# A change to a kernel

A Trainium2 kernel in raw Bass. Each change is traced through the code before it is run; then its result is given, and at the end why.

## The inputs

From the reference program:

~~~python
D_MODEL = 1024
BATCH = 1
SEQ = 256
DEPTH = 1
ML_HEADS = 4
ML_DQK = 128
ML_DV = 128
ML_W = ML_HEADS * ML_DQK
ML_CHUNK = 64
ML_CONV = 4
NSA_QH = 8
NSA_KVH = 2
NSA_DH = 64
NSA_GROUP = NSA_QH // NSA_KVH
NSA_W = NSA_QH * NSA_DH
NSA_KV_W = NSA_KVH * NSA_DH
CMP_BLOCK = 32
CMP_STRIDE = 16
CMP_HIDDEN = 256
SEL_BLOCK = 64
SEL_TOPN = 8
SEL_FORCE_BONUS = 1e4
WINDOW = 512
Q_BLOCK = 128
MEM_LEN = 256
MEM_HEADS = 4
MEM_DH = 128
MEM_W = MEM_HEADS * MEM_DH
N_EXPERTS = 32
TOP_K = 4
D_FF = D_MODEL
SWIGLU_ALPHA = 1.702
SWIGLU_LIMIT = 7.0
MOE_BLOCK = 256
N_BRANCH = 3
ROPE_THETA = 10000.0
EPS = 1e-6
NEG = -1e30
IN_SPLITS = (ML_W, ML_W, ML_HEADS * ML_DV, ML_HEADS * ML_DV, ML_HEADS, ML_HEADS,
             NSA_W, NSA_KV_W, NSA_KV_W, NSA_KV_W, NSA_KV_W, NSA_KV_W, NSA_KV_W, NSA_QH * 3,
             MEM_W, N_BRANCH * D_MODEL)
D_IN = sum(IN_SPLITS)
kernel_name = "hybrid_mlstm_nsa_memxattn_moe_block"
~~~

The reference program's inputs, by name, type and shape:

~~~text
x: float32 [1, 256, 1024]
mem: float32 [1, 256, 1024]
g_mix: float32 [1, 1024]
w_in: float32 [1, 1024, 6944]
ml_conv_w: float32 [1, 4, 1024]
ml_conv_b: float32 [1, 1024]
ml_b_i: float32 [1, 4]
ml_b_f: float32 [1, 4]
ml_g_out: float32 [1, 4, 128]
nsa_g_q: float32 [1, 64]
nsa_g_k: float32 [1, 3, 64]
cmp_pos_k: float32 [1, 32, 64]
cmp_w1_k: float32 [1, 32, 64, 256]
cmp_b1_k: float32 [1, 256]
cmp_w2_k: float32 [1, 256, 64]
cmp_pos_v: float32 [1, 32, 64]
cmp_w1_v: float32 [1, 32, 64, 256]
cmp_b1_v: float32 [1, 256]
cmp_w2_v: float32 [1, 256, 64]
g_mem: float32 [1, 1024]
w_mem_kv: float32 [1, 1024, 1024]
mem_g_q: float32 [1, 128]
mem_g_k: float32 [1, 128]
w_br_ml: float32 [1, 512, 1024]
w_br_nsa: float32 [1, 512, 1024]
w_br_mem: float32 [1, 512, 1024]
w_out: float32 [1, 1024, 1024]
g_ffn: float32 [1, 1024]
w_router: float32 [1, 1024, 32]
b_router: float32 [1, 32]
w_gu: float32 [1, 32, 1024, 2048]
b_gu: float32 [1, 32, 2048]
w_down: float32 [1, 32, 1024, 1024]
b_down: float32 [1, 32, 1024]
~~~

## The kernel

This version passes the check below. Parts that the changes do not touch are left out, as marked.

~~~python
from contextlib import ExitStack
import numpy as np
import concourse.bass as bass
from concourse import mybir
F32 = mybir.dt.float32
I32 = mybir.dt.int32
ALU = mybir.AluOpType
ACT = mybir.ActivationFunctionType
AX = mybir.AxisListType
P = 128
D = 1024
SEQ = 256
NT = SEQ // P
KT = D // P
# ... lines 15 to 21 left out
NE, TOPK = 32, 4
SLOT_TOK = 32
ITEMS = NE + SEQ * TOPK // SLOT_TOK
PAIRS = ITEMS // 2
PAD_AT = 27
SEATS = [0, 1, 16, 8, 24, 12, 20, 28, 4, 22, 26, 6, 30, 10, 18, 14, 2, 3, 27, 5, 11, 19, 13, 21, 29, 23, 7, 25, 9, 15, 17, 31]
assert sorted(SEATS) == list(range(NE))
AT_ORDER, AT_PACK, AT_LAST = NE, 2 * NE, 2 * NE + PAIRS
# ... lines 30 to 74 left out
TAIL = ["lT", "lg", "rank", "first", "rT", "it", "itw"]
# ... lines 76 to 82 left out
        at = [x for x in X1 + TAIL if x != "wo11"].index(name)
# ... lines 84 to 87 left out
def const_table():
    parts, at = {}, 0
    cols = []
    def add(name, a):
        nonlocal at
        full = np.zeros((P, a.shape[1]), np.float32)
        full[:a.shape[0]] = a
        parts[name] = (at, a.shape[1])
# ... lines 96 to 101 stand in the diff
    add("strict", (p[:, None] < p[None, :]).astype(np.float32))
    ends = np.arange(NCMP) * CMP_STRIDE + CMP_BLOCK - 1
    ok = np.stack([ends[None, :] <= (p + P * i)[:, None] for i in range(NT)], 1)
    add("cmp01", ok.astype(np.float32).reshape(P, -1))
    add("cmpadd", np.where(ok, np.float32(0), np.float32(NEG)).astype(np.float32).reshape(P, -1))
    half = DH // 2
    inv = np.power(10000.0, (-np.arange(half, dtype=np.float32) / np.float32(half)).astype(np.float64))
    inv = inv.astype(np.float32)
    def rope(pos):
        ang = (pos.astype(np.float32)[:, None] * inv[None, :]).astype(np.float64)
        return np.cos(ang).astype(np.float32), np.sin(ang).astype(np.float32)
    for i in range(NT):
        c, s = rope(p + P * i)
        add(f"cos{i}", c)
        add(f"sin{i}", s)
# ... lines 117 to 134 stand in the diff
    add("ones", np.ones((P, P), np.float32))
# ... lines 136 to 142 stand in the diff
def hybrid_layer(nc, A, const, out):
    with ExitStack() as ctx:
        def sb(name, *shape, dt=F32):
            return ctx.enter_context(nc.sbuf_tensor(name, list(shape), dt))
        sems = {}
        def S(name):
            if name not in sems:
                sems[name] = ctx.enter_context(nc.semaphore(name))
# ... lines 151 to 161 stand in the diff
            where[name] = mem[:, a:a + n]
            a += n
        sp_, qk, vo, mT, cp, nqr, bg0, bg1 = [where[x] for x in ("sp_", "qk", "vo", "mT", "cp", "nqr", "bg0", "bg1")]
        kcv, vcol, bcg, st, cst, gcol = [where[x] for x in ("kcv", "vcol", "bcg", "st", "cst", "gcol")]
        qk = qk.rearrange("p (j t) -> p j t", j=8)
        ring = where["ring"].rearrange("p (s n) -> p s n", n=SLOT)
        slots_at = [LOOP_SP + SLOT * (n + 1) for n in range(10)] + [LOOP_SP, SLOT_LAST]
        slot = [mem[:, a:a + SLOT] for a in slots_at]
        uT = where["uT"].rearrange("p (k t) -> p k t", k=KT)
        x_sb = where["x_sb"].rearrange("p (i d) -> p i d", i=NT)
        nkv = where["nkv"].rearrange("p (i n) -> p i n", i=NT)
# ... lines 173 to 180 stand in the diff
        w_it = sb("w_it", P, NT, ITEMS)
        idx = sb("idx", 1, AT_LAST + 1, dt=I32)
        banks = [ctx.enter_context(nc.psum_tensor(f"bank{i}", [P, 512], F32)) for i in range(NB)]
        bank_full = [S(f"bank_full{i}") for i in range(NB)]
        bank_free = [S(f"bank_free{i}") for i in range(NB)]
# ... lines 186 to 192 stand in the diff
            eng.wait_ge(bank_full[BANK[job]], TURN[job] + 1)
        def read(ins, job):
            return ins.then_inc(bank_free[BANK[job]], 1)
        def was_read(eng, job):
            eng.wait_ge(bank_free[BANK[job]], TURN[job] + 1)
        def mid(ap, n):
            return ap.unsqueeze(1).to_broadcast([ap.shape[0], n, ap.shape[1]])
        def last(ap, n):
            return ap.unsqueeze(2).to_broadcast([ap.shape[0], ap.shape[1], n])
        ident = C("ident")
# ... lines 203 to 205 left out
        memT = mT[:, :].rearrange("p (k t) -> p k t", k=KT)
        mergedT = mT[:, :].rearrange("p (k t) -> p k t", k=KT)
        mkv = sc[:, :].rearrange("p (i d) -> p i d", i=NT)
        pre = cp[:, :].rearrange("p (j t) -> p j t", j=8)
        x2 = sc[:, :].rearrange("p (i d) -> p i d", i=NT)
# ... lines 211 to 214 left out
        vec = bg0[0:VROWS, 0:P]
        gvec = bg0[0:8, 384:512]
        wgw = bg0[:, 128:384].rearrange("p (k n) -> p k n", k=KT)
# ... lines 218 to 238 left out
        Pm = [sp_[:, 800 * b:800 * b + 512].rearrange("p (i m) -> p i m", i=NT) for b in range(2)]
        PTm = [sp_[:, 1600 + 1024 * b:1600 + 1024 * b + 512].rearrange("p (m t) -> p m t", m=2) for b in range(2)]
        gws = sp_[:, 1312:1312 + SEQ]
        sqA = sp_[:, 1600:2624].rearrange("p (i n) -> p i n", i=NT)
        sqB = sp_[:, 2624:3648].rearrange("p (i n) -> p i n", i=NT)
        Dt = sp_[:, 0:384]
        wd = [sp_[:, 384:768], sp_[:, 768:1152]]
        num = sp_[:, 1152:2184].rearrange("p (h i e) -> p h i e", h=4, i=NT)
        hml = sp_[:, 2184:3208].rearrange("p (i h e) -> p i h e", i=NT, h=4)
        Sn = [sp_[:, 800 * b:800 * b + 798] for b in range(2)]
        PTn = [sp_[:, 1600 + 1024 * b:2624 + 1024 * b] for b in range(2)]
        g_q, g_k = bcg[:, 0:64], bcg[:, 64:256]
        g_ml, g_mq, g_mk = bg1[:, 1280:1792], bg1[:, 1792:1920], bg1[:, 1920:2048]
        b_r = bcg[:, 256:288]
        r_f, r_B, r_g, r_M, r_nm = (rows[:, 256 * n:256 * n + 256] for n in range(5))
        Gm = sp_[:, 0:128].rearrange("p (i g n) -> p i g n", i=NT, g=2)
        Gw = sp_[:, 128:384].rearrange("p (i g n) -> p i g n", i=NT, g=2)
        STs = sp_[:, 384:640]
        xgT = sp_[:, 640:1152].rearrange("p (c n) -> p c n", c=KT)
        gt, ut, sg, actT = [sp_[:, 1152 + 256 * n:1408 + 256 * n] for n in range(4)]
        y_sb = mq[:, 0:1024]
        brow = [mq[:, 1024 + 512 * row:1536 + 512 * row] for row in range(2)]
        brow_in = (S("brow_even"), S("brow_odd"))
        lg = route[:, 0:64].rearrange("p (i e) -> p i e", i=NT)
        top = route[:, 64:80].rearrange("p (i e) -> p i e", i=NT)
        sel = route[:, 80:144].rearrange("p (i e) -> p i e", i=NT)
# ... lines 265 to 271 stand in the diff
        place = route[0:32, 282:283]
        seat = route[0:32, 284:285]
        Eit = route[0:32, 288:288 + ITEMS]
        Ait = route[0:32, 352:352 + ITEMS]
        cntc = route[0:32, 416:416 + SEQ // SLOT_TOK - 1]
        keyrow = route[0:32, 424:424 + NE]
        over = route[0:32, 456:456 + NE]
        Hs = route[0:32, 488:488 + NE]
        AA = route[0:32, 520:521 + 2 * NE]
        few = route[0:32, 896:896 + PAIRS]
        pairs = route[0:32, 936:937]
        total = route[0:32, 938:939]
        pad = route[0:32, 940:941]
        starts = route[0:32, 616:616 + 2 * NE]
        picked = route[0:32, 680:680 + 2 * NE].rearrange("p (a n) -> p a n", a=2)
        ends = route[0:32, 746:748]
        first, end = ends[:, 0:1], ends[:, 1:2]
        before = route[0:1, 752:752 + NE]
        nlast = route[0:1, 786:787]
        packs = route[0:1, 792:792 + ITEMS].rearrange("p (j g) -> p j g", g=2)
        packed = route[0:1, 856:856 + PAIRS]
        squares = sp_[:, 1152:2176]
        lTs = sp_[:, 640:640 + SEQ]
        ACC = [[banks[2 * i + h] for h in range(2)] for i in range(NT)]
        BG, BX, BH = banks[4], banks[5], [banks[6], banks[7]]
        out_t = out[0].rearrange("(i p) d -> p i d", p=P)
        w_in = A["w_in"][0]
        w_mkv = A["w_mem_kv"][0]
        w_gu, b_gu, w_dn = A["w_gu"][0], A["b_gu"][0], A["w_down"][0]
        block = ctx.enter_context(nc.Block())
        def slot_no(q, odd):
            return q if not odd else NSLOT + q if q < 4 else 6 + q
        def load_chunk(sp, e, q, odd):
            if q < 4:
                n, src = 2, w_gu[e].rearrange("(p c) n -> p c n", p=P)[:, 2 * q:2 * q + 2, :]
            else:
                n, src = 2, w_dn[e].rearrange("(c p two) n -> p c (two n)", p=P, two=2)[:, 2 * (q - 4):2 * (q - 4) + 2, :]
            n_slot = slot_no(q, odd)
            sp.dma_start(slot[n_slot].rearrange("p (c n) -> p c n", c=n), src).then_inc(w_full[n_slot], 16)
# ... lines 311 to 320 left out
        def _(sp):
            for i in range(NT):
                sp.dma_start(memn[:, i, :], A["mem"][0][P * i:P * i + P, :]).then_inc(mem_in[i], 16)
            def cols(a, c0, n=512):
                return a[:, c0:c0 + n].rearrange("(c p) n -> p c n", p=P)
            src = {
                "mk": cols(w_mkv, 0), "mv": cols(w_mkv, 512), "mq": cols(w_in, C_MQ),
                "qk0": cols(w_in, 0), "qk1": cols(w_in, 512), "v": cols(w_in, C_V), "o": cols(w_in, C_O),
                "nq": cols(w_in, C_NQ), "nkv": cols(w_in, C_NKV), "kcvc": cols(w_in, C_KCVC, 256),
                "w1k": A["cmp_w1_k"][0].rearrange("(m l) d f -> (l d) m f", l=2),
                "w1v": A["cmp_w1_v"][0].rearrange("(m l) d f -> (l d) m f", l=2),
                "wbm": cols(A["w_br_mem"][0], 0, D), "wbl": cols(A["w_br_ml"][0], 0, D),
                "wbn": cols(A["w_br_nsa"][0], 0, D),
                "wo0": cols(A["w_out"][0], 0), "wo1": cols(A["w_out"][0], 512),
            }
            for b, name in enumerate(("bgl", "bgn", "bgm")):
                for h in range(2):
                    src[f"{name}{h}"] = cols(w_in, C_BR + D * b + 512 * h)
            def everywhere(dst, a):
                sp.dma_start(dst, a.partition_broadcast(P)).then_inc(S("bc_in"), 16)
            for n, (name, _) in enumerate(CHUNKS):
# ... lines 342 to 344 left out
                dst = ring[:, n % NSLOT, 0:s.shape[1] * s.shape[2]].rearrange("p (c n) -> p c n", c=s.shape[1])
                if n == 0:
# ... lines 347 to 350 left out
                    for i in range(NT):
                        sp.dma_start(x_sb[:, i, :], A["x"][0][P * i:P * i + P, :]).then_inc(S(f"x_in{i}"), 16)
                    sp.wait_ge(w_full[0], 16)
                    continue
                sp.dma_start(dst, s).then_inc(w_full[n % NSLOT], 16)
# ... lines 356 to 363 stand in the diff
                    everywhere(g_q, A["nsa_g_q"][0])
                    everywhere(g_k, A["nsa_g_k"][0].rearrange("b d -> (b d)"))
                    everywhere(g_ml, A["ml_g_out"][0].rearrange("b d -> (b d)"))
                    everywhere(b_r, A["b_router"][0])
                if n == 5:
                    sp.dma_start(wgw[:, :, 0:8], w_in[:, C_IF:C_IF + 8].rearrange("(c p) n -> p c n", p=P)).then_inc(S("small_in"), 16)
                    sp.dma_start(wgw[:, :, 8:32], w_in[:, C_NG:C_NG + 24].rearrange("(c p) n -> p c n", p=P)).then_inc(S("small_in"), 16)
                    sp.dma_start(bif[:, 0:1], A["ml_b_i"].rearrange("a h -> h a")).then_inc(S("small_in"), 16)
                    sp.dma_start(bif[:, 1:2], A["ml_b_f"].rearrange("a h -> h a")).then_inc(S("small_in"), 16)
            sp.dma_start(wr, A["w_router"][0].rearrange("(c p) n -> p c n", p=P)).then_inc(S("wr_in"), 16)
            arrived(sp, "hv")
            load_chunk(sp, 1, 0, True)
            for q in (5, 0, 1):
                arrived(sp, ("bgn01", "bgn11", None, None, None, "pl11")[q])
                load_chunk(sp, 0, q, False)
            arrived(sp, "nv3")
            load_chunk(sp, 1, 1, True)
            arrived(sp, "pn11")
            load_chunk(sp, 0, 2, False)
# ... lines 383 to 388 stand in the diff
                arrived(sp, f"wo{q - 3}1")
# ... lines 390 to 429 stand in the diff
                sp.dma_start(out_t[:, 0, o:o + 512], x2[:, 0, o:o + 512]).then_inc(S("out_done"), 16)
            sp.wait_ge(S("out_done"), 16 * 2 * NT)
        @block.gpsimd
        def _(pool):
            powers = [0]
            def power(ap):
                powers[0] += 1
                pool.wait_ge(S("mean_ready"), powers[0])
                nc.gpsimd.tensor_tensor(ap, ap, C("mhalf")[0:ap.shape[0], 0:ap.shape[1]], ALU.pow).then_inc(S("rstd_done"), 1)
            pool.wait_ge(S("first_in"), 16)
            for c in range(8, 12):
                power(st[:, c:c + 1])
# ... lines 442 to 448 stand in the diff
                power(st[:, c:c + 8])
            power(st[:, 168:176])
            for c in range(144, 152, 2):
# ... lines 452 to 456 left out
        def _(pe):
            at = [0]
            def begin(job):
                assert JOBS[at[0]] == job, (job, JOBS[at[0]])
                at[0] += 1
                if TURN[job] >= 1:
                    pe.wait_ge(bank_free[BANK[job]], TURN[job])
                return banks[BANK[job]]
            def done(mm, job):
                mm.then_inc(bank_full[BANK[job]], 1)
# ... lines 467 to 470 left out
            def transposes(job, parts):
                b = begin(job)
                for o, a in parts:
                    mm = nc.tensor.transpose(b[0:a.shape[1], o:o + a.shape[0]], a, ident[0:a.shape[0], 0:a.shape[0]])
                done(mm, job)
            def tiles(a):
                return [a[:, k, :] for k in range(KT)]
# ... lines 478 to 486 left out
            pe.wait_ge(S("first_in"), 16)
# ... lines 488 to 515 left out
            pe.wait_ge(S("cst_in"), 32)
# ... lines 517 to 682 left out
            def nsa_scores(h0):
                j, g = h0 // 2, h0 // GROUP
                two = (0, 1)
                late, early = [], []
# ... lines 687 to 780 left out
            def wo(hh, i):
                w = slot3(f"wo{hh}", KT, 512)
                b = begin(f"wo{hh}{i}")
                for k in range(KT):
                    pe.wait_ge(S("merged"), 5 + k // 2)
                    mm = nc.tensor.matmul(b[:, :], mg[k][:, P * i:P * i + P], w[:, k, :], start=k == 0, stop=k == KT - 1)
                done(mm, f"wo{hh}{i}")
# ... lines 788 to 799 left out
            b = begin("lT")
            for k in range(KT):
# ... lines 802 to 804 left out
                mm = nc.tensor.matmul(b[32 * g:32 * g + 32, 0:SEQ], wr[:, k, :], uT[:, k, :], start=k < 4, stop=k >= 4)
            done(mm, "lT")
            was_read(pe, "lT")
            b = begin("lg")
            for i in range(NT):
                mm = nc.tensor.matmul(b[:, NE * i:NE * i + NE], lTs[:, P * i:P * i + P], C("sum4"), start=True, stop=True)
            done(mm, "lg")
            for name in ("pn00", "pn01", "pn10", "pn11", "wo00", "wo01", "wo10", "wo11"):
                was_read(pe, name)
# ... lines 814 to 825 stand in the diff
            nc.tensor.matmul(b[:, NE:2 * NE], ones, sel[:, 0, :], start=True, stop=False)
            nc.tensor.matmul(b[:, NE:2 * NE], C("strict"), sel[:, 1, :], start=False, stop=True)
            for i in range(NT):
                nc.tensor.matmul(b[0:NE, 96:96 + NE], ones[:, 0:NE], sel[:, i, :], start=i == 0, stop=i == NT - 1)
# ... lines 830 to 845 stand in the diff
                o = ITEMS * i
                nc.tensor.matmul(b[:, o:o + ITEMS], rTs[:, P * i:P * i + P], Eit, start=True, stop=False)
                nc.tensor.matmul(b[:, o:o + ITEMS], ones[0:NE, :], Ait, start=False, stop=True)
# ... lines 849 to 861 stand in the diff
            def gather(j, first):
                pe.wait_ge(S("G_ready"), j + 1)
                for half, b in ((0, BX), (1, BG)):
                    if half and not first:
                        pe.wait_ge(S("y_evac"), j * 2 - 1)
                    for c in range(4):
                        for t in range(NT):
                            o = P * (4 * half + c)
                            mm = nc.tensor.matmul(b[:, 64 * c:64 * c + 64], x2[:, t, o:o + P],
                                                  Gm[:, t].rearrange("p g n -> p (g n)"), start=t == 0, stop=t == NT - 1)
                    mm.then_inc(S("g_full"), 1)
            def scatter():
                for t in range(NT):
                    for hh in range(2):
                        mm = nc.tensor.matmul(ACC[t][hh][:, :], STs[:, P * t:P * t + P],
                                              y_sb[:, 512 * hh:512 * hh + 512], start=False, stop=False, skip_group_check=True)
                mm.then_inc(S("scattered"), 1)
            def last_scatter(pairs):
                for hh in range(2):
                    if hh == 0:
                        pe.wait_ge(S("y_evac"), pairs * 2)
                    else:
                        pe.wait_ge(S("last_y"), 1)
                    for t in range(NT):
# ... lines 886 to 894 stand in the diff
                    mm = nc.tensor.matmul(BH[n][p:p + 32, :], ones[p:p + 1, 0:32], brow[row][p:p + 1, :],
                                          start=False, stop=False, skip_group_check=True)
                mm.then_inc(S("brow_used"), 1)
            def trunk_turns(n_slot):
                return TRUNK_TURNS[n_slot] if n_slot < NSLOT else 0
            def landed(q, e, odd):
                n_slot = slot_no(q, odd)
                pe.wait_ge(w_full[n_slot], e * 8 + (8 if odd else 16 * (trunk_turns(n_slot) + 1)))
                return slot[n_slot]
            def up(q, e, n, odd):
                if q == 0:
                    pe.wait_ge(brow_in[odd], e * 32 + (32 if odd else 64))
                w = landed(q, e, odd).rearrange("p (c n) -> p c n", c=2)
                for c in range(2):
                    k = 2 * q + c
                    for s in range(4):
                        mm = nc.tensor.matmul(BH[n][32 * s:32 * s + 32, :], xgT[:, k, 32 * n:32 * n + 32],
                                              w[:, c, 512 * s:512 * s + 512], start=k == 0, stop=k == KT - 1,
                                              skip_group_check=True)
                mm.then_inc(S("gu_done"), 1)
            def turn(i, n, j):
                pe.wait_ge(S("act_ready"), i + 1)
                for two in range(2):
                    a = ut.rearrange("p (f two) -> p f two", two=2)[:, :, two]
                    mm = nc.tensor.transpose(BX[:, P * two:P * two + P], a, ident)
                if n == 1:
                    pe.wait_ge(S("Gw_ready"), j + 1)
                    for t in range(NT):
                        mm = nc.tensor.transpose(BX[:, 256 + P * t:256 + P * t + P], Gw[:, t].rearrange("p g n -> p (g n)"), ident)
                mm.then_inc(S("a_full"), 1)
            def down(e, odd):
                for d in range(2):
                    w = landed(4 + d, e, odd).rearrange("p (c n) -> p c n", c=4)
                    for c in range(2):
                        for two in range(2):
                            o = P * two + 32 * (2 * d + c)
                            for hh in range(2):
                                mm = nc.tensor.matmul(BG[64 * hh + 32 * two:64 * hh + 32 * two + 32, :], actT[:, o:o + 32],
                                                      w[:, 2 * c + two, 512 * hh:512 * hh + 512],
                                                      start=d + c == 0, stop=d + c == 2, skip_group_check=True)
                    mm.then_inc(S("down_done"), 1)
# ... lines 936 to 940 left out
            def pair(j, first=False):
                pack = pe.value_load(idx[0:1, bass.ds(j + AT_PACK, 1)], min_val=0, max_val=NE ** 3 - 1)
                left, right, before = pack & 31, (pack >> 5) & 31, pack >> 10
                i = j * 2
                if not first:
                    gather(j, False)
# ... lines 947 to 967 stand in the diff
                    pe.wait_ge(S("a_evac"), i)
                    either(before, lambda odd: down(before, odd))
# ... lines 970 to 983 stand in the diff
                either(right, right_late)
            pe.wait_ge(S("x2_ready"), 2)
            gather(0, True)
            pe.wait_ge(S("idx_ready"), 1)
            last_pair = pe.value_load(idx[0:1, AT_LAST:], min_val=NE // 2 - 1, max_val=PAIRS - 1)
            was_read(pe, "it")
            pair(0, first=True)
# ... lines 991 to 1003 stand in the diff
            def copy(job, dst, src):
# ... lines 1005 to 1011 stand in the diff
                                     accum_out=st[:, i:i + 1]).then_inc(S("sumsq"), 1)
                act.wait_ge(S("sumsq"), i + 1)
            for i in range(NT):
                act.wait_ge(S(f"x_in{i}"), 16)
                nc.scalar.activation(uT[:, 4:8, :].rearrange("p k t -> p (k t)"), x_sb[:, i, :], ACT.Square,
                                     accum_out=st[:, 2 + i:3 + i]).then_inc(S("sumsq"), 1)
                act.wait_ge(S("sumsq"), 3 + i)
            def copy_and_square(job, dst, sq):
                arrived(act, job)
                nc.scalar.activation(dst, bank(job)[:, :], ACT.Copy)
# ... lines 1022 to 1025 left out
            for i in range(NT):
                job, r = f"mk{i}", st[:, 8 + i:9 + i]
                arrived(act, job)
                nc.scalar.activation(mkv[:, i, 0:512], bank(job)[:, :], ACT.Copy, scale=r)
                read(nc.scalar.activation(sqA[:, i, :], bank(job)[:, :], ACT.Square, scale=r), job)
            for i in range(NT):
                job = f"mv{i}"
                arrived(act, job)
                read(nc.scalar.activation(mkv[:, i, 512:1024], bank(job)[:, :], ACT.Copy, scale=st[:, 8 + i:9 + i]), job)
            for i in range(NT):
                copy_and_square(f"mq{i}", mqn[:, i, :], sqB[:, i, :])
            arrived(act, "uT11")
            act.wait_ge(S("pad_zero"), 1)
            for n in range(4):
                copy(f"qk{n}", pre[:, 2 * n:2 * n + 2, 3:3 + SEQ],
# ... lines 1041 to 1112 left out
            nc.scalar.activation(sp_[:, 0:1024], hml.rearrange("p i h e -> p (i h e)"), ACT.Square).then_inc(S("h_sq"), 1)
# ... lines 1114 to 1155 left out
            def nsa_turned(h):
                if h >= 2:
                    arrived(act, f"nv{h // 2 - 1}")
                for br, job in enumerate((f"tA{h}", f"tB{h}")):
                    arrived(act, job)
                    nc.scalar.activation(PTn[h % 2][:, 384 * br:384 * br + 384], bank(job)[:, 0:384], ACT.Copy)
                    read(nc.scalar.activation(PTn[h % 2][0:NCMP, 768 + P * br:768 + P * br + P],
                                              bank(job)[0:NCMP, 384:512], ACT.Copy), job)
            nsa_exp(0)
            nsa_exp(1)
            for h in range(QH):
# ... lines 1167 to 1173 left out
                if h % 2 == 1:
                    copy(f"nv{h // 2}", hT_nsa[h // 2], bank(f"nv{h // 2}")[:, 0:256])
# ... lines 1176 to 1180 left out
            copy("lT", lTs, bank("lT")[:, 0:SEQ])
            act.wait_ge(S("lg_ready"), 1)
            for i in range(NT):
                ins = nc.scalar.activation(lg[:, i, :], lg[:, i, :], ACT.Exp, bias=st[:, 120 + i:121 + i])
            ins.then_inc(S("lg_exp"), 1)
            for i in range(NT):
# ... lines 1187 to 1193 stand in the diff
            def results(i, n, scattered=None, last=False):
                act.wait_ge(S("a_full"), i + 1)
                nc.scalar.activation(actT, BX[:, 0:256], ACT.Copy).then_inc(S("a_evac"), 1)
                if n == 1:
                    nc.scalar.activation(STs, BX[:, 256:512], ACT.Copy).then_inc(S("st_evac"), 1)
                if scattered is not None:
                    act.wait_ge(S("scattered"), scattered)
                act.wait_ge(S("down_done"), i * 2 + 2)
                ins = nc.scalar.activation(y_sb[64 * n:64 * n + 64, 0:512], BG[0:64, :], ACT.Copy)
                if not last:
                    ins = nc.scalar.activation(y_sb[64 * n:64 * n + 64, 512:1024], BG[64:P, :], ACT.Copy)
                ins.then_inc(S("y_evac"), 1)
            def pair(j, first=False):
                if not first:
                    results(j * 2 - 1, 1)
                gates(j * 2)
                results(j * 2, 0, None if first else j)
                gates(j * 2 + 1)
            act.wait_ge(S("idx_ready"), 1)
            last_pair = act.value_load(idx[0:1, AT_LAST:], min_val=NE // 2 - 1, max_val=PAIRS - 1)
            pair(0, first=True)
            with act.Fori(1, last_pair + 1) as j:
                pair(j)
            results(last_pair * 2 + 1, 1, last=True)
            for hh in range(2):
                act.wait_ge(S("sum_ready"), 2 * hh + 2)
                o = 512 * hh
                nc.scalar.activation(x2[:, 1, o:o + 512], ACC[1][hh][:, :], ACT.Copy).then_inc(S("out_low"), 1)
                act.wait_ge(S("out_low"), hh + 1)
                act.dma_start(out_t[:, 1, o:o + 512], x2[:, 1, o:o + 512]).then_inc(S("out_done"), 16)
        @block.vector
        def _(dve):
            V = nc.vector
            counts = {}
            def step(ins, name="dve"):
                counts[name] = counts.get(name, 0) + 1
                ins.then_inc(S(name), 1)
                dve.wait_ge(S(name), counts[name])
# ... lines 1232 to 1260 left out
            dve.wait_ge(S("cst_in"), 32)
# ... lines 1262 to 1483 left out
            for h in range(2):
                if h == 1:
                    x1_part(1, 1)
                for i in range(NT):
                    job = f"xT{i}{h}"
                    arrived(dve, job)
                    read(V.tensor_tensor(uT[:, 4 * h:4 * h + 4, P * i:P * i + P],
                                         bank(job)[:, :].rearrange("p (k t) -> p k t", k=4),
                                         last(vcol[:, 92 + 4 * h:96 + 4 * h], P), ALU.mult), job)
            for i in range(NT):
                dve.wait_ge(S("sumsq"), 5 + i)
                rstd(st[:, 12 + i:13 + i], st[:, 4 + i:5 + i], D)
            arrived(dve, "lg")
            for i in range(NT):
                ins = V.scalar_tensor_tensor(out=lg[:, i, :], in0=bank("lg")[:, NE * i:NE * i + NE], scalar=st[:, 12 + i:13 + i],
                                             in1=b_r, op0=ALU.mult, op1=ALU.add)
            step_read(ins, "lg")
            for i in range(NT):
                ins = V.max(top[:, i, :], lg[:, i, :])
            step(ins)
            for i in range(NT):
                V.tensor_scalar(sel[:, i, :], lg[:, i, :], top[:, i, TOPK - 1:TOPK], None, ALU.is_gt)
                ins = V.tensor_scalar(eqv[:, i, :], lg[:, i, :], top[:, i, TOPK - 1:TOPK], None, ALU.is_equal)
# ... lines 1507 to 1517 left out
            step(V.tensor_tensor(sel, sel, cum, ALU.add), "sel_ready")
            dve.wait_ge(S("lg_exp"), 1)
            wts = w_it[:, :, 0:NE]
# ... lines 1521 to 1527 stand in the diff
            step(V.tensor_copy(count, bank("rank")[0:NE, 64:65]))
            V.scalar_tensor_tensor(out=keyrow, in0=count_row, scalar=float(NE), in1=C("key")[0:NE, :], op0=ALU.mult, op1=ALU.add)
            V.tensor_scalar(cntc, C("full")[0:NE, :], count, None, ALU.is_lt)
            step(V.scalar_tensor_tensor(out=keycol, in0=count, scalar=float(NE), in1=C("keycol")[0:NE, :], op0=ALU.mult, op1=ALU.add))
            V.tensor_reduce(nit, cntc, AX.X, ALU.add)
            step(V.tensor_scalar(over, keyrow, keycol, None, ALU.is_gt))
            V.tensor_scalar(nit, nit, 1.0, None, ALU.add)
            step(V.tensor_reduce(place, over, AX.X, ALU.add))
            n32 = C("iota")[0:NE, 0:NE]
            step(V.scalar_tensor_tensor(out=over, in0=n32, scalar=place, in1=C("seat")[0:NE, :], op0=ALU.is_equal, op1=ALU.mult))
            step(V.tensor_reduce(seat, over, AX.X, ALU.add))
            V.tensor_scalar(AA[:, 0:NE], n32, seat, None, ALU.is_gt)
            step(V.tensor_scalar(AA[:, NE:2 * NE], n32, seat, None, ALU.is_ge), "seats_ready")
            rk = rank_it[:, :, 0:NE]
            step_read(V.scalar_tensor_tensor(out=rk, in0=bank("rank")[:, 0:64].rearrange("p (i e) -> p i e", i=2), scalar=-UNSEL,
                                             in1=sel, op0=ALU.add, op1=ALU.mult), "rank")
            step(V.tensor_scalar(rk, rk, UNSEL, None, ALU.add), "rank_ready")
            step(V.tensor_scalar(Hs, n32, seat, None, ALU.is_equal))
            arrived(dve, "first")
            step(V.tensor_copy(total, bank("first")[0:NE, 2 * NE:2 * NE + 1]))
            twos = C("iota")[0:NE, :].rearrange("p (k two) -> p k two", two=2)[:, :, 0]
# ... lines 1549 to 1551 left out
            step_read(V.scalar_tensor_tensor(out=starts, in0=C("later")[0:NE, :], scalar=pad, in1=bank("first")[0:NE, 0:2 * NE],
                                             op0=ALU.min, op1=ALU.add), "first")
# ... lines 1554 to 1565 left out
            step(V.tensor_copy(rank_it[:, :, 0:ITEMS], bank("it")[:, 0:2 * ITEMS].rearrange("p (i k) -> p i k", i=2)))
# ... lines 1567 to 1570 left out
            def onehot(j):
                V.tensor_tensor(Gm, slots(32), of_pair(rank_it, j, 32), ALU.is_equal).then_inc(S("G_ready"), 1)
            def weighted(j):
                V.tensor_tensor(Gw, slots(64), of_pair(rank_it, j, 64), ALU.is_equal).then_inc(S("Gw_made"), 1)
                dve.wait_ge(S("Gw_made"), j + 1)
                V.tensor_tensor(Gw, Gw, of_pair(w_it, j, 64), ALU.mult).then_inc(S("Gw_ready"), 1)
            onehot(0)
            seat_row = bank("it")[0:1, 2 * ITEMS:3 * ITEMS].rearrange("p (j g) -> p j g", g=2)
            step(V.tensor_tensor(packs, seat_row, mid(C("pack")[0:1, :], PAIRS), ALU.mult))
# ... lines 1580 to 1582 left out
            step_read(V.tensor_copy(idx[0:1, AT_ORDER:AT_ORDER + NE], bank("it")[0:1, 3 * ITEMS:3 * ITEMS + NE]), "it")
            step(V.tensor_copy(idx[0:1, AT_PACK:AT_PACK + PAIRS], packed), "idx_ready")
            def activate(i, n):
                dve.wait_ge(S("gu_done"), i * 4 + 4)
# ... lines 1587 to 1595 left out
            def pair(j, first=False, final=False):
                for half, b in ((0, BX), (1, BG)):
                    dve.wait_ge(S("g_full"), j * 2 + (half + 1))
                    V.tensor_tensor(xgT[:, 4 * half:4 * half + 4, :], b[:, 0:256].rearrange("p (c n) -> p c n", c=4),
                                    last(gcol[:, 4 * half:4 * half + 4], 64), ALU.mult).then_inc(S("g_evac"), 1)
# ... lines 1601 to 1616 left out
            dve.wait_ge(S("down_done"), last_pair * 4 + 4)
            V.tensor_copy(y_sb[64:P, 512:1024], BG[64:P, :]).then_inc(S("last_y"), 1)
            for hh in range(2):
                dve.wait_ge(S("sum_ready"), 2 * hh + 1)
                V.tensor_copy(x2[:, 0, 512 * hh:512 * hh + 512], ACC[0][hh][:, :]).then_inc(S("out_high"), 1)
# ... lines 1622 to 1625 left out
def kernel(**inputs):
# ... lines 1627 to 1629 left out
    arrays, A = {}, {}
    for name in _INS:
        a = np.ascontiguousarray(inputs[name])
        arrays[f"in_{name}"] = a
        A[name] = nc.dram_tensor(f"in_{name}", a.shape, mybir.dt.from_np(a.dtype), kind="ExternalInput").ap()
    arrays["shape_consts"] = CONST
    const = nc.dram_tensor("shape_consts", CONST.shape, F32, kind="ExternalInput").ap()
# ... lines 1637 to 1640 left out
~~~

## The check

Each version is built for the chip and then run in the instruction-level simulator with its race detector on. The run must end, and the outputs must be finite and agree with the reference within bounds. A version can fail by a data race, a semaphore race, a deadlock, NaN or inf, wrong values, a read of memory that it has not written, or a refusal by the build. The simulator fills memory that was never written with NaN and refuses most reads of bytes that still belong to an earlier tile.

## Change 1, to the kernel above

~~~diff
--- before.py
+++ after.py
@@ -96,6 +96,17 @@
         at += a.shape[1]
         cols.append(full)
     p = np.arange(P)
+    add("iota", np.tile(np.arange(ITEMS, dtype=np.float32), (P, 1)))
+    add("full", np.tile(np.arange(SLOT_TOK, SEQ, SLOT_TOK, dtype=np.float32), (P, 1)))
+    add("pcol", p[:, None].astype(np.float32))
+    n = np.arange(NE)
+    key = (NE - 1 - n + np.where(n == 0, 1 << 20, 0) + np.where(n == 1, 1 << 19, 0)).astype(np.float32)
+    add("key", np.tile(key, (P, 1)))
+    add("keycol", key[:, None])
+    add("seat", np.tile(np.array(SEATS, np.float32), (P, 1)))
+    later = [m > PAD_AT for m in range(NE + 1)]
+    add("later", np.tile(np.array(later[:NE] + later[1:], np.float32), (P, 1)))
+    add("pack", np.tile(np.float32(NE) ** np.arange(2, dtype=np.float32), (P, 1)))
     causal = np.where(p[None, :] > p[:, None], np.float32(NEG), np.float32(0)).astype(np.float32)
     add("mask256", np.concatenate([np.zeros((P, P), np.float32), causal], 1))
     add("upper", (p[:, None] <= p[None, :]).astype(np.float32))
@@ -117,18 +128,7 @@
     c, s = rope(np.tile(ends, KVH))
     add("cosc", c)
     add("sinc", s)
-    add("iota", np.tile(np.arange(ITEMS, dtype=np.float32), (P, 1)))
-    add("full", np.tile(np.arange(SLOT_TOK, SEQ, SLOT_TOK, dtype=np.float32), (P, 1)))
     add("sum4", np.tile(np.eye(32, dtype=np.float32), (4, 1)))
-    add("pcol", p[:, None].astype(np.float32))
-    n = np.arange(NE)
-    key = (NE - 1 - n + np.where(n == 0, 1 << 20, 0) + np.where(n == 1, 1 << 19, 0)).astype(np.float32)
-    add("key", np.tile(key, (P, 1)))
-    add("keycol", key[:, None])
-    add("seat", np.tile(np.array(SEATS, np.float32), (P, 1)))
-    later = [m > PAD_AT for m in range(NE + 1)]
-    add("later", np.tile(np.array(later[:NE] + later[1:], np.float32), (P, 1)))
-    add("pack", np.tile(np.float32(NE) ** np.arange(2, dtype=np.float32), (P, 1)))
     add("mhalf", np.full((P, 8), -0.5, np.float32))
     add("ident", np.eye(P, dtype=np.float32))
     add("slots", np.tile(np.arange(SLOT_TOK, dtype=np.float32), (P, 2)))
@@ -136,7 +136,8 @@
     return np.concatenate(cols, 1), parts
 CONST, CPART = const_table()
 FIRST = CPART["mhalf"][0], CPART["slots"][0]
-KEPT = CPART["ident"][0]
+LATE = CPART["mask256"][0]
+KEPT = CPART["ident"][0] - LATE
 VROWS = 92
 LOOP_SP = 2176
 SLOT_LAST = LOOP_SP + 11 * SLOT
@@ -151,11 +152,11 @@
             return sems[name]
         pieces = [("sp_", 3712), (None, 512), ("x_sb", 2048), ("ring", NSLOT * SLOT), ("qk", 2048), ("vo", 2056),
                   ("cp", 8 * (SEQ + 3)), ("nqr", 1024), ("nkv", NT * 512), ("bg1", 2048), ("bg0", 2048), ("mT", 2048),
-                  ("uT", 2048), ("route", 944), ("b_dn", D), ("kcv", 158), ("vcol", 8 + VROWS), ("bcg", 288), ("st", 176),
+                  ("uT", 2048), ("kcv", 158), ("vcol", 8 + VROWS), ("bcg", 288), ("st", 176),
                   ("gsb", NT * 24), ("bif", 2), ("wr", KT * NE)]
         spare = SLOT_LAST + SLOT - sum(n for _, n in pieces) - KEPT
         assert spare >= 0
-        pieces += [(None, spare), ("cst", CONST.shape[1]), ("gcol", KT)]
+        pieces += [(None, spare), ("cst", CONST.shape[1] - LATE), ("gcol", KT)]
         mem = sb("mem", P, sum(n for _, n in pieces))
         where, a = {}, 0
         for name, n in pieces:
@@ -173,8 +174,8 @@
         gsb = where["gsb"].rearrange("p (i n) -> p i n", i=NT)
         wr = where["wr"].rearrange("p (k n) -> p k n", k=KT)
         bif = where["bif"][0:4, :]
-        b_dn = where["b_dn"][0:NE, :]
-        route = where["route"]
+        late = sp_[:, 896:896 + LATE]
+        route = sp_[:, 1232:2176]
         sc = sb("sc", P, 2048)
         mq = sb("mq", P, 2048)
         rank_it = sb("rank_it", P, NT, ITEMS + 2)
@@ -186,7 +187,7 @@
         w_full = [S(f"w_full{i}") for i in range(NSLOTS)]
         def C(name):
             a, n = CPART[name]
-            return cst[:, a:a + n]
+            return late[:, a:a + n] if a < LATE else cst[:, a - LATE:a - LATE + n]
         def bank(job):
             return banks[BANK[job]]
         def arrived(eng, job):
@@ -265,7 +266,9 @@
         eqv = route[:, 144:208].rearrange("p (i e) -> p i e", i=NT)
         cum = route[:, 208:272].rearrange("p (i e) -> p i e", i=NT)
         ngt = route[:, 272:274]
-        rTs = mq[0:32, 0:512]
+        wTs = mq[:, 0:256]
+        rTs = mq[0:NE, 256:512]
+        b_dn = mq[:, 512:768]
         nit = route[0:32, 276:277]
         count = route[0:32, 278:279]
         keycol = route[0:32, 280:281]
@@ -356,8 +359,8 @@
                 if n == 1:
                     for args in vec_rows:
                         load_rows(sp, *args)
-                    sp.dma_start(cst[:, 0:FIRST[0]], const[:, 0:FIRST[0]]).then_inc(S("cst_in"), 16)
-                    sp.dma_start(cst[:, FIRST[1]:], const[:, FIRST[1]:]).then_inc(S("cst_in"), 16)
+                    sp.dma_start(cst[:, 0:FIRST[0] - LATE], const[:, LATE:FIRST[0]]).then_inc(S("cst_in"), 16)
+                    sp.dma_start(cst[:, FIRST[1] - LATE:], const[:, FIRST[1]:]).then_inc(S("cst_in"), 16)
                     sp.dma_start(gcol, A["g_ffn"][0].rearrange("(p c) -> p c", c=KT)).then_inc(S("gcol_in"), 16)
                     everywhere(g_mk, A["mem_g_k"][0])
                     everywhere(g_mq, A["mem_g_q"][0])
@@ -383,6 +386,9 @@
             for e in range(2):
                 for n in range(4):
                     sp.dma_start(brow[e][32 * n:32 * n + 1, :], b_gu[e:e + 1, 512 * n:512 * n + 512]).then_inc(brow_in[e], 16)
+            sp.dma_start(late, const[:, 0:LATE]).then_inc(S("late_in"), 16)
+            for g in range(4):
+                sp.dma_start(b_dn[32 * g:32 * g + 32, :], A["b_down"][0][:, 256 * g:256 * g + 256]).then_inc(S("bdn_in"), 16)
             sp.wait_ge(S("merged"), 8)
             load_chunk(sp, 1, 2, True)
             for q in (3, 4):
@@ -390,40 +396,29 @@
                 load_chunk(sp, 0, q, False)
             arrived(sp, "lT")
             load_chunk(sp, 1, 3, True)
-            arrived(sp, "it")
+            arrived(sp, "rank")
             sp.wait_ge(S("x2_ready"), 2)
             load_chunk(sp, 1, 4, True)
-            def load_round(n, odd, ups=True, downs=(4, 5)):
-                if ups:
-                    f = sp.value_load(idx[0:1, bass.ds(n, 1)], min_val=0, max_val=ITEMS - 1)
-                    ahead = sp.value_load(idx[0:1, bass.ds(n + (AT_ORDER + 1), 1)], min_val=0, max_val=NE - 1)
-                    sp.wait_ge(S("brow_used"), f + 1)
-                    for m in range(4):
-                        sp.dma_start(brow[not odd][32 * m:32 * m + 1, :],
-                                     b_gu[bass.ds(ahead, 1), 512 * m:512 * m + 512]).then_inc(brow_in[not odd], 16)
-                    for q in (0, 1):
-                        sp.wait_ge(S("gu_done"), f * 4 + (q + 1))
-                        load_chunk(sp, ahead, q, not odd)
-                if len(downs) == 2:
-                    here = sp.value_load(idx[0:1, bass.ds(n + AT_ORDER, 1)], min_val=0, max_val=NE - 1)
-                    g = sp.value_load(idx[0:1, bass.ds(n - 1, 1)], min_val=0, max_val=ITEMS - 1)
-                    for q in downs:
-                        sp.wait_ge(S("down_done"), g * 2 + (q - 3))
-                        load_chunk(sp, here, q, odd)
-                else:
-                    sp.wait_ge(S("bdn_done"), 1)
-                    load_chunk(sp, 1, 5, True)
-                if ups:
-                    for q in (2, 3):
-                        sp.wait_ge(S("gu_done"), f * 4 + (q + 1))
-                        load_chunk(sp, ahead, q, not odd)
+            sp.wait_ge(S("wts_ready"), 1)
+            load_chunk(sp, 1, 5, True)
+            def load_round(n, odd):
+                f = sp.value_load(idx[0:1, bass.ds(n, 1)], min_val=0, max_val=ITEMS - 1)
+                ahead = sp.value_load(idx[0:1, bass.ds(n + (AT_ORDER + 1), 1)], min_val=0, max_val=NE - 1)
+                for q in range(4):
+                    sp.wait_ge(S("gu_done"), f * 4 + (q + 1))
+                    load_chunk(sp, ahead, q, not odd)
+                    if q == 1:
+                        sp.wait_ge(S("brow_used"), f + 1)
+                        for m in range(4):
+                            sp.dma_start(brow[not odd][32 * m:32 * m + 1, :],
+                                         b_gu[bass.ds(ahead, 1), 512 * m:512 * m + 512]).then_inc(brow_in[not odd], 16)
+                for q in (4, 5):
+                    sp.wait_ge(S("down_done"), f * 2 + (q - 3))
+                    load_chunk(sp, ahead, q, not odd)
             sp.wait_ge(S("idx_ready"), 1)
-            load_round(1, True, downs=(5,))
-            with sp.Fori(1, NE // 2 - 1) as r:
-                load_round(r * 2, False)
+            with sp.Fori(0, NE // 2 - 1) as r:
                 load_round(r * 2 + 1, True)
-            load_round(NE - 2, False)
-            load_round(NE - 1, True, ups=False)
+                load_round(r * 2 + 2, False)
             for hh in range(2):
                 o = 512 * hh
                 sp.wait_ge(S("out_high"), hh + 1)
@@ -442,7 +437,6 @@
             for c in range(16, 32, 4):
                 power(st[:, c:c + 4])
             arrived(pool, "mv1")
-            pool.dma_start(b_dn, A["b_down"][0]).then_inc(S("bdn_in"), 16)
             pool.dma_start(w2[:, 0], A["cmp_w2_k"][0].rearrange("(f p) d -> p f d", p=P)).then_inc(S("w2_in"), 16)
             pool.dma_start(w2[:, 1], A["cmp_w2_v"][0].rearrange("(f p) d -> p f d", p=P)).then_inc(S("w2_in"), 16)
             for c in (128, 136):
@@ -814,12 +808,17 @@
             def keep_x1(i, hh):
                 nc.tensor.matmul(ACC[i][hh][:, :], ident, x_sb[:, i, 512 * hh:512 * hh + 512],
                                  start=True, stop=False, skip_group_check=True)
-            def add_b_down(i, hh):
-                return nc.tensor.matmul(ACC[i][hh][:, :], rTs[:, 256 + P * i:256 + P * i + P],
-                                        b_dn[:, 512 * hh:512 * hh + 512], start=False, stop=False, skip_group_check=True)
-            keep_x1(0, 0)
-            keep_x1(0, 1)
-            keep_x1(1, 0)
+            def add_b_down():
+                for i, g in ((0, 0), (0, 2), (1, 1), (1, 3), (0, 1), (0, 3), (1, 0), (1, 2)):
+                    nc.tensor.matmul(ACC[i][g // 2][:, 256 * (g % 2):256 * (g % 2) + 256],
+                                     wTs[32 * g:32 * g + 32, P * i:P * i + P], b_dn[32 * g:32 * g + 32, :],
+                                     start=False, stop=False, skip_group_check=True)
+            def warm(b, n, a=cst[:, KEPT:KEPT + 320]):
+                for _ in range(n):
+                    nc.tensor.matmul(b[:, 0:a.shape[1]], ident, a, start=True, stop=True, skip_group_check=True)
+            for i in range(NT):
+                for hh in range(2):
+                    keep_x1(i, hh)
             pe.wait_ge(S("sel_ready"), 1)
             b = begin("rank")
             nc.tensor.matmul(b[:, 0:NE], C("strict"), sel[:, 0, :], start=True, stop=True)
@@ -830,16 +829,24 @@
             for i in range(NT):
                 mm = nc.tensor.matmul(b[0:NE, 64:65], sel[:, i, :], ones[:, 0:1], start=i == 0, stop=i == NT - 1)
             done(mm, "rank")
-            keep_x1(1, 1)
+            was_read(pe, "lT")
+            warm(bank("rT"), 3)
             pe.wait_ge(S("seats_ready"), 1)
             b = begin("first")
             done(nc.tensor.matmul(b[0:NE, 0:2 * NE + 1], nit.to_broadcast([NE, NE]), AA, start=True, stop=True), "first")
             pe.wait_ge(S("rank_ready"), 1)
-            transposes("rT", [(P * i, rank_it[:, i, 0:NE]) for i in range(NT)]
-                       + [(256 + P * i, w_it[:, i, 0:NE]) for i in range(NT)])
-            was_read(pe, "rT")
-            pe.wait_ge(S("bdn_in"), 16)
-            add_b_down(0, 0)
+            b = begin("rT")
+            for i in range(NT):
+                nc.tensor.transpose(b[0:NE, P * i:P * i + P], rank_it[:, i, 0:NE], ident)
+            for i in range(NT):
+                for g in range(4):
+                    mm = nc.tensor.matmul(b[32 * g:32 * g + 32, 256 + P * i:256 + P * i + P], w_it[:, i, 0:NE], ident,
+                                          start=True, stop=True)
+            done(mm, "rT")
+            was_read(pe, "lg")
+            warm(bank("it"), 3)
+            pe.wait_ge(S("late_in"), 16)
+            pe.wait_ge(S("ranks_turned"), 1)
             pe.wait_ge(S("items_ready"), 1)
             b = begin("it")
             for i in range(NT):
@@ -849,13 +856,15 @@
             nc.tensor.matmul(b[0:1, 2 * ITEMS:3 * ITEMS], seat, Eit, start=True, stop=True)
             mm = nc.tensor.matmul(b[0:1, 3 * ITEMS:3 * ITEMS + NE], C("pcol")[0:NE, :], Hs, start=True, stop=True)
             done(mm, "it")
-            add_b_down(0, 1)
+            was_read(pe, "rT")
+            pe.wait_ge(S("bdn_in"), 16 * 4)
+            add_b_down()
             for name in TAIL[-4:-2]:
                 was_read(pe, name)
             def item_weights():
                 b = begin("itw")
                 for i in range(NT):
-                    mm = nc.tensor.matmul(b[:, ITEMS * i:ITEMS * i + ITEMS], rTs[:, 256 + P * i:256 + P * i + P], Eit,
+                    mm = nc.tensor.matmul(b[:, ITEMS * i:ITEMS * i + ITEMS], wTs[0:NE, P * i:P * i + P], Eit,
                                           start=True, stop=True)
                 done(mm, "itw")
                 assert at[0] == len(JOBS)
@@ -886,9 +895,6 @@
                         mm = nc.tensor.matmul(ACC[t][hh][:, :], STs[:, P * t:P * t + P],
                                               y_sb[:, 512 * hh:512 * hh + 512], start=False, stop=True, skip_group_check=True)
                         mm.then_inc(S("sum_ready"), 1)
-            def warm(n, cols):
-                for _ in range(n):
-                    nc.tensor.matmul(BH[0][:, 0:cols], ident, x2[:, 0, 0:cols], start=True, stop=True, skip_group_check=True)
             def bias(n, row):
                 for s in range(4):
                     p = 32 * s
@@ -947,21 +953,18 @@
                 def left_early(odd):
                     up(0, left, 0, odd)
                     bias(0, odd)
-                    if not first:
-                        turn(i - 1, 1, j - 1)
-                    up(1, left, 0, odd)
                 def left_late(odd):
-                    up(2, left, 0, odd)
-                    up(3, left, 0, odd)
+                    for q in range(1, 4):
+                        up(q, left, 0, odd)
                 def right_early(odd):
                     up(0, right, 1, odd)
                     bias(1, odd)
-                    turn(i, 0, j)
-                    up(1, right, 1, odd)
                 def right_late(odd):
-                    up(2, right, 1, odd)
-                    up(3, right, 1, odd)
+                    for q in range(1, 4):
+                        up(q, right, 1, odd)
                 pe.wait_ge(S("g_evac"), j * 2 + 1)
+                if not first:
+                    turn(i - 1, 1, j - 1)
                 either(left, left_early)
                 pe.wait_ge(S("g_evac"), j * 2 + 2)
                 if not first:
@@ -970,14 +973,12 @@
                 either(left, left_late)
                 if first:
                     item_weights()
-                    for hh in range(2):
-                        mm = add_b_down(1, hh)
-                    mm.then_inc(S("bdn_done"), 1)
                     was_read(pe, "itw")
                 else:
                     pe.wait_ge(S("y_evac"), j * 2)
                     pe.wait_ge(S("st_evac"), j)
                     scatter()
+                turn(i, 0, j)
                 either(right, right_early)
                 pe.wait_ge(S("a_evac"), i + 1)
                 either(left, lambda odd: down(left, odd))
@@ -991,13 +992,13 @@
             with pe.Fori(1, last_pair + 1) as j:
                 pair(j)
             last_seat = (pe.value_load(idx[0:1, bass.ds(last_pair + AT_PACK, 1)], min_val=0, max_val=NE ** 3 - 1) >> 5) & 31
-            warm(1, 512)
+            warm(BH[0], 1, x2[:, 0, 0:512])
             turn(last_pair * 2 + 1, 1, last_pair)
-            warm(1, 256)
+            warm(BH[0], 1, x2[:, 0, 0:256])
             pe.wait_ge(S("y_evac"), last_pair * 2 + 1)
             pe.wait_ge(S("a_evac"), last_pair * 2 + 2)
             either(last_seat, lambda odd: down(last_seat, odd))
-            warm(1, 128)
+            warm(BH[0], 1, x2[:, 0, 0:128])
             last_scatter(last_pair + 1)
         @block.scalar
         def _(act):
@@ -1005,7 +1006,7 @@
                 arrived(act, job)
                 read(nc.scalar.activation(dst, src, ACT.Copy), job)
             act.dma_start(gvec, lines(A["g_mem"])).then_inc(S("gvec_in"), 16)
-            act.dma_start(cst[:, FIRST[0]:FIRST[1]], const[:, FIRST[0]:FIRST[1]]).then_inc(S("first_in"), 16)
+            act.dma_start(cst[:, FIRST[0] - LATE:FIRST[1] - LATE], const[:, FIRST[0]:FIRST[1]]).then_inc(S("first_in"), 16)
             for i in range(NT):
                 act.wait_ge(mem_in[i], 16)
                 nc.scalar.activation(uT[:, 0:4, :].rearrange("p k t -> p (k t)"), memn[:, i, :], ACT.Square,
@@ -1187,7 +1188,9 @@
                 act.wait_ge(S("rstd_done"), 17 + i)
                 nc.scalar.activation(x2[:, i, :].rearrange("p (c d) -> p d c", c=KT), x_sb[:, i, :].rearrange("p (d c) -> p d c", c=KT),
                                      ACT.Copy, scale=st[:, 12 + i:13 + i]).then_inc(S("x2_ready"), 1)
-            copy("rT", rTs, bank("rT")[0:NE, :])
+            arrived(act, "rT")
+            nc.scalar.activation(rTs, bank("rT")[0:NE, 0:256], ACT.Copy).then_inc(S("ranks_turned"), 1)
+            copy("rT", wTs, bank("rT")[:, 256:512])
             def gates(i):
                 act.wait_ge(S("g_clip"), i + 1)
                 nc.scalar.activation(sg, gt, ACT.Sigmoid, scale=ALPHA).then_inc(S("g_sig"), 1)
@@ -1521,7 +1524,8 @@
             step(V.tensor_tensor(wts, lg, sel, ALU.mult))
             step(V.tensor_reduce(st[:, 122:124], wts, AX.X, ALU.add))
             step(V.reciprocal(st[:, 122:124], st[:, 122:124]))
-            step(V.tensor_tensor(wts, wts, last(st[:, 122:124], NE), ALU.mult))
+            step(V.tensor_tensor(wts, wts, last(st[:, 122:124], NE), ALU.mult), "wts_ready")
+            dve.wait_ge(S("late_in"), 16)
             step(V.memset(AA[:, 2 * NE:], 1.0))
             arrived(dve, "rank")
             count_row = bank("rank")[0:NE, 96:96 + NE]
~~~

### Trace

1. The hunks in order.
 - `const_table`: eight constants move in front of `mask256`.
 - `LATE` is new and `KEPT` is reduced by it.
 - Pieces: `route` and `b_dn` leave `mem`, and `cst` is shortened.
 - `late` becomes `sp_[:, 896:896 + LATE]` and `route` becomes `sp_[:, 1232:2176]`.
 - `C` splits its lookup at `LATE`.
 - `wTs`, `rTs` and `b_dn` become views of `mq[:, 0:768]`.
 - SP: shifted constant loads, new `late_in` and four `bdn_in` loads, earlier odd chunks 4 and 5, simpler `load_round`.
 - Pool: its `b_dn` load goes.
 - PE: `keep_x1` all up front, `add_b_down` in 32-row groups, `warm`, new `rT` layout, moved `turn`.
 - ACT: `rT` evacuated in two parts, with `ranks_turned`. DVE: `wts_ready` and a wait on `late_in`.

2. Constant sizes. ITEMS = 32 + 1024/32 = 64. Late columns: 64 + 7 + 1 + 32 + 1 + 32 + 64 + 2 = 203, so `late` is `sp_[:, 896:1099]`. `route` is 944 wide, 1232 to 2176, and its highest view, `pad`, ends at 941. The two do not touch. `C("key")`, `C("seat")` and the rest begin below 203; `mask256` maps to column 0 of `cst`. The load ranges shift by the same `LATE`, so every kept column is loaded.

3. Is `late` written before its readers? DVE waits `late_in` 16 before `C("key")`; PE waits the same before `C("pcol")` in `it`. The DMA is issued after `arrived(sp, "pn11")`, which follows the NSA heads whose `Sn[1]` covers 800:1598. `lTs` ends at 896. Later `xgT` (640:1152) covers `late`, but DVE writes it only after `g_full`, which PE raises after `it`; DVE's own late reads end in `step`s. The region closes at both ends.

4. `route` in `sp_`. `squares` (1152:2176) overlaps it, but DVE waits `sumsq` 5 + i before `lg` is written. `PTn[0]` was read by the NSA value matmuls, before `pn11`. At the far end, `gt`, `ut`, `sg`, `actT` occupy 1152:2176. Which route view is still read in the loop? `item_weights` reads `Eit`, route 288:352, which is `sp_[0:32, 1520:1584]`, inside `ut` (1408:1664). PE raises `gu_done` to 4 at `left_late` and only then reads `Eit`. `activate(0, 0)` waits `gu_done` 4, so by that wait alone it could write `ut` too soon. What orders it is whether DVE's first pair waits for `itw` before activating; lines 1601 to 1616 are left out. If it does, PE reaches `item_weights` without needing `act_ready`, so no deadlock comes of it. The place stays open.

5. `mq` views. `wTs` 0:256, `rTs` 256:512, `b_dn` 512:768 are disjoint, and `brow` begins at 1024. ACT writes `rTs`, then `ranks_turned`; PE waits it before `it`. `copy("rT", wTs, ...)` raises the bank's single free count, and PE waits `was_read(pe, "rT")` before `add_b_down`. `y_sb` covers all three, but its first write follows `down_done` 2, after `item_weights` in PE order. Four loads give `bdn_in` 64, and the wait is `16 * 4`. Prior users of `mq[:, 512:768]` at `pn11` are in left-out lines.

6. `rT` contents. Transposes write partitions 0:32, columns 0:256. Then for each i, four matmuls with K = 128 and M = 32 put the weights' transpose at partitions 32g, columns 256:512. All 128 partitions of that half are written, and each group is a single matmul, so cleared bits do not matter. ACT's reads cover only written parts.

7. `add_b_down`. Group g multiplies `wTs[32g:32g+32]` by `b_down[:, 256g:]` into `ACC[i][g // 2]` at `256 * (g % 2)`: the right columns. `keep_x1` opened all four banks with `start=True` over 512 columns, so `start=False` adds. The Trainium skill's PSUM page warns of two row tiles writing one bank × quadrant at once. The order goes (bank, row) 00/0, 01/2, 10/1, 11/3, 00/1, 01/3, 10/0, 11/2: four different banks come before any repeats. The fifth uses row group 1 behind the third, which began after the first, and has the same 256 columns. The overlap is thereby avoided.

8. `warm`. The default operand is `cst[:, KEPT:KEPT + 320]`: ident 128 + slots 64 + ones 128, all loaded. `warm(bank("rT"), 3)` follows `was_read(pe, "lT")`, and `warm(bank("it"), 3)` follows `was_read(pe, "lg")`; with four rotating tail banks those are the former users. The real jobs restart the banks.

9. Early odd chunks. Slot 10 is `mem[2176:6272]`, including `x_sb`. SP waits `rank` and `x2_ready` 2. All `keep_x1` now precede `rank` on PE, and the Trainium skill's TensorE page says matmuls complete in program order. Slot 11 starts at 47232 and covers `uT`'s last 32 columns, `st`, `bcg`, `wr` and unkept constants. After `wts_ready`, the `st[:, 122:124]` reads are over, `strict` was finished at `rank`, `sum4` at `lg`, and ACT's `st[:, 12 + i]` at `x2_ready`. Every `C` used later is in `late` or at or beyond `ident`. Closed.

10. `load_round`. Fori(0, 15) gives n = 1, 2; in the middle 15, 16; last 29, 30. Round n loads seat n + 1 into seat n - 1's parity, with f = idx[n]. Ups wait `gu_done` 4f + 1 to 4f + 4, downs wait `down_done` 2f + 1 and 2f + 2. The old form loaded seat n's downs against idx[n - 1], the same pairing one round on. Seats 2 to 31 get all six chunks, seats 0 and 1 are preloaded, and the counts per slot are unchanged. Can SP's wait for `down(f)` starve PE? `down(f)` comes behind the first ups of item f + 1, whose seat was loaded in round n - 1 against an older item. No cycle. The bias row is replaced after `brow_used` f + 1.

11. Moved turns. `turn(i - 1, 1, j - 1)` writes BX after `g_evac` 2j + 1, and needs `act_ready` i, whose ups ended in the previous pair. `turn(i, 0, j)` follows `st_evac` j, so BX has been read; `act_ready` i + 1 needs `gates(2j)` after `results(2j - 1)`, which needs `down(before)`, already issued. `ut` is rewritten only after the next item's `gu_done`, later than its turn. `up(0, right)` into BH[1] follows `turn(i - 1, 1)`, hence the earlier read. For the first pair, `was_read(pe, "itw")` precedes it.

12. Weighing. Values line up, and each new semaphore has matching counts. The riskiest new access is `Eit` read by `item_weights` under `ut`; its closing wait would be DVE's `itw` wait in omitted lines, and no printed line shows the opposite order. The other freed regions were guarded consistently with the new waits. The forecast is a pass, with a data race at that place as the main alternative.

Verdict before the run: it passes the check (chance of passing: 64 in 100).

### Result

The version failed with a data race.

~~~text
PsumBankConflict: PSUM bank conflict (core 0): PE WRITE(bank0) and the earlier PE WRITE(bank0) both use PSUM bank 0, partitions 0-31, and nothing orders them: the earlier instruction is PE instruction #914 and engine PE is only synchronized with PE instructions through #904. PSUM collision: two Tensor Engine matmuls from different row tiles (stationary operands at SBUF partitions 0 and 32, tiling mode 32x128) write the same PSUM bank quadrant (partitions 0-127 and 0-127) without ordering. The PE array runs different row tiles of one tiling mode concurrently; on trn2 this is NRT error 1004 (PSUM_COLLISION) at 4 or more fp32 columns per matmul and silently wrong sums at 1-2 columns.
Prior Instruction I-1711 :  PE Matmult wait:S[bdn_in]>=64 out=[dt.float32@bank0_set:[[512, 128], [1, 256]]] in=[dt.float32@mq_set+512:[[2048, 32], [1, 256]], dt.float32@mq_set:[[2048, 32], [1, 128]]] start_tensor_calc=False stop_tensor_calc=False tile_size=(32, 128) tile_position=(0, 0) 
Current Instruction I-1715 :  PE Matmult out=[dt.float32@bank0_set+256:[[512, 128], [1, 256]]] in=[dt.float32@mq_set+66048:[[2048, 32], [1, 256]], dt.float32@mq_set+65536:[[2048, 32], [1, 128]]] start_tensor_calc=False stop_tensor_calc=False tile_size=(32, 128) tile_position=(32, 0) 
~~~

## Trying a fix

The message names two PE writes to bank 0, partitions 0-31. Prior I-1711, which is #914, is the first product of `add_b_down`: tile_position (0, 0), `mq_set+512`, columns from 0. Current I-1715 is the fifth: `b_dn` at 32 * 2048 + 512 = 66048, tile_position (32, 0), columns from 256. In the change's tuple, (0, 0) and (0, 1) both reach `ACC[0][0]`. The three products between them only space them in the queue, and PE is known complete only through #904. Step 7 took spacing for order. Entries six to eight repeat it in the other banks. The repair can prove the first four complete before the fifth starts. One increment on the fourth and one wait do so for all four banks; reordering cannot, since each bank needs two row tiles.

~~~diff
--- before.py
+++ after.py
@@ -810,8 +810,12 @@
                                  start=True, stop=False, skip_group_check=True)
             def add_b_down():
-                for i, g in ((0, 0), (0, 2), (1, 1), (1, 3), (0, 1), (0, 3), (1, 0), (1, 2)):
-                    nc.tensor.matmul(ACC[i][g // 2][:, 256 * (g % 2):256 * (g % 2) + 256],
-                                     wTs[32 * g:32 * g + 32, P * i:P * i + P], b_dn[32 * g:32 * g + 32, :],
-                                     start=False, stop=False, skip_group_check=True)
+                for n, (i, g) in enumerate(((0, 0), (0, 2), (1, 1), (1, 3), (0, 1), (0, 3), (1, 0), (1, 2))):
+                    if n == 4:
+                        pe.wait_ge(S("bdn_half"), 1)
+                    mm = nc.tensor.matmul(ACC[i][g // 2][:, 256 * (g % 2):256 * (g % 2) + 256],
+                                          wTs[32 * g:32 * g + 32, P * i:P * i + P], b_dn[32 * g:32 * g + 32, :],
+                                          start=False, stop=False, skip_group_check=True)
+                    if n == 3:
+                        mm.then_inc(S("bdn_half"), 1)
             def warm(b, n, a=cst[:, KEPT:KEPT + 320]):
                 for _ in range(n):
~~~

Matmuls complete in program order, so the fourth product's increment covers the first four, and each bank's second row tile comes after the wait. `add_b_down` runs once, so the count of 1 is exact, and PE needs no other engine to reach it. The cost is one more semaphore. The bias rows use several row tiles but write separate quadrants. What remains is a hidden race, above all `Eit` under `ut` from step 4, which rests on left-out lines. Chance of passing: 77 in 100.

The patched version failed with a data race.

~~~text
RaceCondition: Single-core race (core 0)
WRITE(mem) without proper synchronization with prior op READ(mem) which is PE instruction #975, but this WRITE is only synchronized with PE instructions through #973.
Prior Instruction I-1882 :  PE Matmult out=[dt.float32@bank7_set+64:[[512, 128], [1, 64]]] in=[dt.float32@mem_set+1520:[[51656, 32], [1, 64]], dt.float32@mq_set+128:[[2048, 32], [1, 128]]] start_tensor_calc=True stop_tensor_calc=True tile_size=(32, 128) tile_position=(0, 0)  update:S[bank_full7]++1
Current Instruction I-3922 : DVE TensorScalarPtr out=[dt.float32@mem_set+1408:[[51656, 128], [1, 256]]] in=[dt.float32@bank6_set+1:[[512, 128], [2, 256]], -7, 7] op0=AluOpType.max reverse0=False op1=AluOpType.min reverse1=False apply_transpose=False is_tensor_scalar_addr=False is_scalar_tensor_tensor=False is_tensor_tensor_scan=False negate_second_output=False  update:S[u_clip]++1
~~~

### A second try, on top of the first

The run shows the first fault gone: the bank 0 conflict is absent, and a second race that it hid appears, the place step 4 left open. The prior access, PE #975, is the second product of `item_weights`, reading `Eit` at `mem_set+1520` on 32 partitions. The current one is DVE's clipped write of `ut`, 1408 to 1664, raising `u_clip`. The change's `route = sp_[:, 1232:2176]` puts `Eit` at 1520 to 1584, inside it. `activate` waits only `gu_done` 4, raised by `up(3, ...)` in `left_late`; that is likely #973, and both products follow it. The reads must precede the increment that admits the write. Calling `item_weights` before `left_late` does that without a new wait; `was_read` stays put. No other printed PE read of `route` follows `left_late`.

~~~diff
--- before.py
+++ after.py
@@ -975,7 +975,8 @@
                     pe.wait_ge(S("a_evac"), i)
                     either(before, lambda odd: down(before, odd))
+                if first:
+                    item_weights()
                 either(left, left_late)
                 if first:
-                    item_weights()
                     was_read(pe, "itw")
                 else:
~~~

PE completes matmuls in program order, so `gu_done` 4 now covers both `Eit` reads before DVE writes `ut`. The product goes to bank 7, while `left_late` writes `BH[0]`, bank 6; `begin` still waits for the bank's former reader, and `was_read` still precedes the right-hand ups into bank 7. Its inputs are ready before the first pair. No wait is added, and the one moved, in `begin`, is already met when PE passes `rank_ready`, so no new cycle appears. A further race over the shared `sp_` or `mq` views in left-out lines is the remaining risk. Chance of passing: 82 in 100.

The patched version passed the check.

The pass bears out both repairs: one completion wait separates the two row tiles in each bank, and `gu_done` 4 now comes after both `Eit` reads. The patch cures both faults in the simulator; it was not run on a chip. It gives up overlap between the fourth and fifth products of `add_b_down`, and puts `item_weights` ahead of `left_late`. The second hunk never ran without the first. The printed code shows no other place to mend.

## Why change 1 failed

The rule that decides the first fault is in the message and in the Trainium skill's PSUM page: different row tiles of one tiling mode may not write the same PSUM bank and quadrant together, and software must order them. Disjoint columns do not help. The original kernel's `add_b_down` used 32 rows from partition 0 throughout, one row tile.

The second fault is an ordinary write after read. A semaphore count admits a later write only over reads that come before its increment, or that another wait covers. `gu_done` 4 was raised before `item_weights` read `Eit`, and no other wait ordered DVE's write behind those reads. Before the change `route` was its own piece of `mem`, so nothing written to `ut` could reach `Eit`.

On a chip this class of collision is measured as error 1004 at four or more columns, so harm is expected. Whether this five-step stagger actually overlaps is not run.

The trace in hindsight. Step 7 reached the right lines and cited the right rule, then closed it with "behind the third, which began after the first, and has the same 256 columns. The overlap is thereby avoided." It assumed that queueing behind row tile 32's earlier matmul orders the fifth behind row tile 0's first one. That is a timing estimate from equal lengths and start order, and the printed loop holds no wait. Listing bank and row tile for the eight pairs gives two row tiles in every one of the four banks, enough to forecast this collision.

Step 4 had the second fault in hand: `Eit` under `ut`, with `gu_done` 4 alone as the guard. It left the place open for the sake of left-out lines, and step 12 still forecast a pass, with this race as the main alternative. The race was real but hidden behind the bank conflict. Step 12 also supposed that a wait by DVE for `itw` would close the place; the second message shows that no such wait comes before the write of `ut`, since DVE is synchronized with PE only through #973. The patched version needs nothing from those lines, since `item_weights` comes before the increment on PE.

To carry over. When a small-K matmul is spread over row groups, tabulate row tile against PSUM bank for each instruction. Two row tiles of one tiling mode in one bank and quadrant need a real wait or an explicit drain between them; disjoint columns or intervening matmuls are neither. When a buffer moves under another, check that its last read comes before the increment that admits the new write, or that another wait covers it.
